# A change to a kernel

A Trainium2 kernel in Tile for eight cores. Each change is traced through the code before it is run; then its result is given, and at the end why.

## The inputs

From the reference program:

~~~python
D_MODEL = 1024
BATCH = 1
SEQ = 512
DEPTH = 1
DA_HEADS = 8
DA_HEAD_DIM = 64
DA_V_DIM = 2 * DA_HEAD_DIM
DA_QK = DA_HEADS * 2 * DA_HEAD_DIM
DA_WIDTH = DA_HEADS * DA_V_DIM
DN_HEADS = 8
DN_KEY_DIM = 128
DN_VAL_DIM = 128
DN_QK = DN_HEADS * DN_KEY_DIM
DN_WIDTH = DN_HEADS * DN_VAL_DIM
DN_CONV = 4
DN_CHUNK = 64
MEM_LEN = 256
CA_HEADS = 4
CA_HEAD_DIM = 256
CA_WIDTH = CA_HEADS * CA_HEAD_DIM
N_BRANCH = 3
BRANCH_WIDTH = 1024
D_FF = 4 * D_MODEL
REL_BUCKETS = 32
REL_MAX_EXACT = 16
REL_MAX_DIST = 128
Q_BLOCK = 128
EPS = 1e-6
IN_SPLITS = (DA_QK, DA_QK, DA_WIDTH,
             DN_QK, DN_QK, DN_WIDTH, DN_WIDTH,
             DN_HEADS, DN_HEADS,
             CA_WIDTH,
             N_BRANCH * D_MODEL)
IN_WIDTH = sum(IN_SPLITS)
SPLIT_IDX = tuple(int(i) for i in np.cumsum(IN_SPLITS)[:-1])
kernel_name = "hybrid_diffattn_gdn_memxattn_gated_merge"
_drawn_inputs = setup_float32
def setup_float32(seed: int = 0) -> dict:
    key = jax.random.key(0)
    ks = jax.random.split(key, 24)
    nrm = jax.random.normal
    f32 = jnp.float32
    return {
        "x": nrm(ks[0], (BATCH, SEQ, D_MODEL), f32),
        "mem": nrm(ks[1], (BATCH, MEM_LEN, D_MODEL), f32),
        "rel_bias": 0.5 * nrm(ks[2], (REL_BUCKETS, DA_HEADS), f32),
        "w_in": nrm(ks[3], (DEPTH, D_MODEL, IN_WIDTH), f32) * D_MODEL ** -0.5,
        "conv_w": nrm(ks[4], (DEPTH, DN_CONV, 2 * DN_QK + DN_WIDTH), f32) * DN_CONV ** -0.5,
        "dn_a_log": jnp.log(jax.random.uniform(ks[5], (DEPTH, DN_HEADS), f32, 1.0, 16.0)),
        "dn_dt_bias": 0.1 * nrm(ks[6], (DEPTH, DN_HEADS), f32),
        "dn_norm_g": 1.0 + 0.1 * nrm(ks[7], (DEPTH, DN_VAL_DIM), f32),
        "da_lambda": 0.1 * nrm(ks[8], (DEPTH, 4, DA_HEAD_DIM), f32),
        "da_subln_g": 1.0 + 0.1 * nrm(ks[9], (DEPTH, DA_V_DIM), f32),
        "mem_norm_g": 1.0 + 0.1 * nrm(ks[10], (DEPTH, D_MODEL), f32),
        "w_mem_kv": nrm(ks[11], (DEPTH, D_MODEL, 2 * CA_WIDTH), f32) * D_MODEL ** -0.5,
        "w_branch": nrm(ks[12], (DEPTH, N_BRANCH, BRANCH_WIDTH, D_MODEL), f32) * BRANCH_WIDTH ** -0.5,
        "w_out": nrm(ks[13], (DEPTH, D_MODEL, D_MODEL), f32) * D_MODEL ** -0.5,
        "ln_mix_pre": 1.0 + 0.1 * nrm(ks[14], (DEPTH, D_MODEL), f32),
        "ln_mix_post": 1.0 + 0.1 * nrm(ks[15], (DEPTH, D_MODEL), f32),
        "ln_ff_pre": 1.0 + 0.1 * nrm(ks[16], (DEPTH, D_MODEL), f32),
        "ln_ff_post": 1.0 + 0.1 * nrm(ks[17], (DEPTH, D_MODEL), f32),
        "w_ff1": nrm(ks[18], (DEPTH, D_MODEL, D_FF), f32) * D_MODEL ** -0.5,
        "w_ff2": nrm(ks[19], (DEPTH, D_FF, D_MODEL), f32) * D_FF ** -0.5,
    }
def setup_float32(seed=0):
    import zlib
    import numpy as np
    out = dict(_drawn_inputs(seed))
    spreads = {}
    factors = {'dn_dt_bias': 36.675,
     'mem_norm_g': 4.746,
     'dn_a_log': 3.177,
     'dn_norm_g': 4.55,
     'da_subln_g': 2.768}
    for name, (base, spread) in spreads.items():
        noise = np.random.default_rng([zlib.crc32(name.encode()), seed]).standard_normal(out[name].shape)
        drawn = base * np.exp(spread * noise) if base else spread * noise
        out[name] = __import__('jax').numpy.asarray(drawn.astype(out[name].dtype))
    for name, factor in factors.items():
        out[name] = (out[name] * factor).astype(out[name].dtype)
    return out
def setup_inputs():
    return {k: jnp.asarray(v).astype(jnp.bfloat16) for k, v in setup_float32(0).items()}
~~~

## The kernel

This version passes the check below. Parts that the changes do not touch are left out, as marked.

~~~python
import math
from contextlib import ExitStack
import numpy as np
import ml_dtypes
import concourse.bass as bass
from concourse import mybir
F32 = mybir.dt.float32
BF = mybir.dt.bfloat16
AF = mybir.ActivationFunctionType
OP = mybir.AluOpType
AX = mybir.AxisListType
ALL8 = ("core_a", "core_b", "hbm")
GROUP = [list(range(8))]
EPS = 1e-6
START_WARM = 40
WARM = 86
WARM_Y = 14
NEG = -1e30
SYNC = mybir.DependencyInfo(mybir.DependencyClass.Sync, mybir.DependencyReason.DATA)
LEVELS = (1, 2, 4, 8, 16, 32, 64)
def input_shard_spec():
    return {
        "rel_bias": (None, ALL8),
        "dn_a_log": (None, ALL8),
        "dn_dt_bias": (None, ALL8),
        "w_ff1": (None, None, ALL8),
    }
def _bucket_of(dist):
    d = np.maximum(dist, 1).astype(np.float32)
    large = 16 + (np.log(d / np.float32(16)) / np.float32(np.log(8.0)) * np.float32(16)).astype(np.int32)
    large = np.minimum(large, 31)
    return np.where(dist < 16, dist, large)
def _consts():
    bf = ml_dtypes.bfloat16
    ident = np.eye(128, dtype=np.float32)
    i = np.arange(128)
    r, c = i[:, None], i[None, :]
    anti = ident[::-1]
    mask_a = np.where(r <= c, 0.0, NEG)
    mask_l = np.where(c < r, 0.0, -NEG)
    lv = []
    for s in LEVELS:
        lv.append(((r // (2 * s) == c // (2 * s)) & ((r // s) % 2 == 1) & ((c // s) % 2 == 0)).astype(np.float32))
    pack = np.concatenate([anti, mask_a, mask_l] + lv, axis=1).astype(bf)
    t = np.arange(640)
    dist = 511 - t
    oh = np.zeros((33, 640), np.float32)
    b = _bucket_of(np.maximum(dist, 0))
    for k in range(640):
        if dist[k] >= 0:
            oh[b[k], k] += 8.0
            oh[31, k] -= 8.0
        else:
            oh[32, k] = NEG
    upper = (r <= c).astype(np.float32)
    return ident.astype(bf), pack, oh.astype(bf), upper
def kernel(tc, ins, outs):
    nc = tc.nc
    V, S, G, PE, SP = nc.vector, nc.scalar, nc.gpsimd, nc.tensor, nc.sync
    ident_np, pack_np, oh_np, upper_np = _consts()
    ident_d = nc.inline_tensor(ident_np, name="c_ident")
    pack_d = nc.inline_tensor(pack_np, name="c_pack")
    oh_d = nc.inline_tensor(oh_np, name="c_oh")
    upper_d = nc.inline_tensor(upper_np, name="c_upper")
    pid = nc.sync.partition_id()
    pidv = nc.vector.partition_id()
    with ExitStack() as ctx:
        wp = ctx.enter_context(tc.tile_pool(name="wp", bufs=1))
        tp = ctx.enter_context(tc.tile_pool(name="tp", bufs=2))
        PSUM = bass.MemoryType.PSUM
        ps = ctx.enter_context(tc.tile_pool(name="ps", bufs=1, space=PSUM))
        p1 = ExitStack()
        sb = p1.enter_context(tc.tile_pool(name="sb", bufs=1))
        def W(shape, name, dt=BF, tag=None):
            return wp.tile(shape, dt, name=name, tag=tag or name)
        def B(shape, name, dt=BF):
            return sb.tile(shape, dt, name=name, tag=name)
        cnt = [0]
        def T(shape, name, dt=F32, bufs=2):
            cnt[0] += 1
            return tp.tile(shape, dt, name=f"{name}_{cnt[0]}", tag=name, bufs=bufs)
        NB = {"pd": 3, "pa": 2, "pw": 1, "pc": 1, "pg": 1}
        def P(shape, dt=F32, tag="pd"):
            cnt[0] += 1
            return ps.tile(shape, dt, name=f"{tag}_{cnt[0]}", tag=tag, bufs=NB[tag])
        ident = W([128, 128], "ident")
        S.dma_start(out=ident[:], in_=ident_d[:, :])
        rows_a = W([8, 128], "rows_a")
        S.dma_start(out=rows_a[:, :], in_=ins["ln_mix_pre"][0].rearrange("(k p) -> k p", p=128))
        x_sb = [W([128, 1024], f"x{t}", tag=f"s{t}") for t in range(4)]
        for t in range(4):
            SP.dma_start(out=x_sb[t][:], in_=ins["x"][0, t * 128:(t + 1) * 128, :])
        rows = W([46, 128], "rows")
        w_in = ins["w_in"][0].rearrange("(k p) n -> p k n", p=128)
        def load_cols(name, off, tag, n=128, mult=128):
            t = W([128, 8, n], name, tag=tag)
            SP.dma_start(out=t[:], in_=w_in[:, :, bass.ds(pid * mult + off, n)])
            return t
        w_k = load_cols("w_k", 4096, "s4")
        wba = W([128, 8, 16], "wba")
        SP.dma_start(out=wba[:], in_=w_in[:, :, 7168:7184])
        wtm = W([128, 8, 130], "wtm", tag="q0")
        SP.dma_start(out=wtm[:, :, 0:128], in_=w_in[:, :, bass.ds(pid * 128 + 2048, 128)])
        SP.dma_start(out=rows[18:30, :],
                     in_=ins["conv_w"][0].rearrange("j (s c) -> (j s) c", s=3)[:, bass.ds(pid * 128, 128)])
        w_q = load_cols("w_q", 3072, "s5")
        w_v = load_cols("w_v", 5120, "s6")
        w_z = load_cols("w_z", 6144, "s11")
        oh = W([33, 640], "oh")
        G.dma_start(out=oh[:], in_=oh_d[:, :])
        rel33 = W([33, 1], "rel33")
        V.memset(rel33[32:33, :], 1.0)
        G.dma_start(out=rel33[0:32, :], in_=ins["rel_bias"][:, :])
        G.dma_start(out=rows[0:8, :], in_=ins["mem_norm_g"][0].rearrange("(k p) -> k p", p=128))
        G.dma_start(out=rows[8:16, :], in_=ins["ln_ff_pre"][0].rearrange("(k p) -> k p", p=128))
        G.dma_start(out=rows[16:17, :], in_=ins["da_subln_g"][:, :])
        G.dma_start(out=rows[17:18, :], in_=ins["dn_norm_g"][:, :])
        G.dma_start(out=rows[30:38, :], in_=ins["ln_mix_post"][0].rearrange("(k p) -> k p", p=128))
        G.dma_start(out=rows[38:46, :], in_=ins["ln_ff_post"][0].rearrange("(k p) -> k p", p=128))
        alog = B([128, 1], "alog")
        G.dma_start(out=alog[:], in_=ins["dn_a_log"][0].partition_broadcast(128))
        dtb = B([128, 1], "dtb")
        G.dma_start(out=dtb[:], in_=ins["dn_dt_bias"][0].partition_broadcast(128))
        upper = B([128, 128], "upper", F32)
        G.dma_start(out=upper[:], in_=upper_d[:, :])
        pack = W([128, 10 * 128], "pack")
        G.dma_start(out=pack[:], in_=pack_d[:, :])
        lamv = W([128, 256], "lamv")
        G.dma_start(out=lamv[:], in_=ins["da_lambda"][0].flatten().partition_broadcast(128))
        w_daq = load_cols("w_daq", 0, "s7")
        w_dak = load_cols("w_dak", 1024, "s8")
        mem_sb = [W([128, 1024], f"mem{t}", tag=f"s{9 + t}") for t in range(2)]
        for t in range(2):
            SP.dma_start(out=mem_sb[t][:], in_=ins["mem"][0, t * 128:(t + 1) * 128, :])
        wm = ins["w_mem_kv"][0].rearrange("(k p) n -> p k n", p=128)
        half_pid = pid // 2
        w_mk = W([128, 8, 256], "w_mk", tag="q1")
        SP.dma_start(out=w_mk[:], in_=wm[:, :, bass.ds(half_pid * 256, 256)])
        w_cq = W([128, 8, 256], "w_cq", tag="q2")
        SP.dma_start(out=w_cq[:], in_=w_in[:, :, bass.ds(half_pid * 256 + 7184, 256)])
        w_mv = W([128, 8, 128], "w_mv", tag="s0")
        SP.dma_start(out=w_mv[:], in_=wm[:, :, bass.ds(pid * 128 + 1024, 128)])
        w_g = [load_cols(f"w_g{i}", 8208 + i * 1024, f"s{1 + i}") for i in range(3)]
        xr = W([64, 1024], "xr", tag="xr")
        SP.dma_start(out=xr[:], in_=ins["x"][0, bass.ds(pid * 64, 64), :])
        wbr = ins["w_branch"][0].rearrange("i (k p) n -> i p k n", p=128)
        w_br = [None, None, None]
        ts = [W([128, 2, 1024], f"w_bra{k}", tag=f"b{k}") for k in range(4)]
        for k in range(4):
            SP.dma_start(out=ts[k][:], in_=wbr[0, :, 2 * k:2 * k + 2, :])
        w_br[0] = [ts[k // 2][:, k % 2, :] for k in range(8)]
        ts = [W([128, 4, 1024], f"w_brc{k}", tag=f"c{k}") for k in range(2)]
        for k in range(4):
            SP.dma_start(out=ts[k // 2][:, 2 * (k % 2):2 * (k % 2) + 2, :], in_=wbr[2, :, 2 * k:2 * k + 2, :])
        w_br[2] = [ts[k // 4][:, k % 4, :] for k in range(8)]
        w_br[1] = []
        for k in range(8):
            t = W([128, 1024], f"w_brb{k}", tag=f"s{4 + k}")
            SP.dma_start(out=t[:], in_=wbr[1, :, k, :])
            w_br[1].append(t[:])
        w_out = W([128, 8, 1024], "w_out")
        w_ov = ins["w_out"][0].rearrange("(k p) n -> p k n", p=128)
        for k in range(0, 8, 2):
            SP.dma_start(out=w_out[:, k:k + 2, :], in_=w_ov[:, k:k + 2, :])
        anti = pack[:, 0:128]
        mask_a = pack[:, 128:256]
        mask_l = pack[:, 256:384]
        lvm = [pack[:, 384 + 128 * i:512 + 128 * i] for i in range(len(LEVELS))]
        S.preload_act_table_set("natural_log_exp_and_others")
        wi = [None]
        def warm(after, n):
            with tc.issue_after(after.ins):
                for _ in range(n):
                    wi[0] = PE.matmul(warm_ps[0][:, 0:128], lhsT=onesb[:], rhs=onesb[:], start=True, stop=True)
        mhalf = W([128, 8], "mhalf", F32)
        V.memset(mhalf[:], -0.5)
        epsb = W([128, 3], "epsb", F32)
        V.memset(epsb[:, 2:3], math.log(EPS))
        V.memset(epsb[:, 0:1], EPS)
        V.memset(epsb[:, 1:2], 4 * EPS)
        ones32 = B([128, 128], "ones32", F32)
        V.memset(ones32[:], 1.0)
        onesb = W([128, 128], "onesb")
        V.memset(onesb[:], 1.0)
        warm_ps = [P([128, 512], tag="pc")]
        for _ in range(START_WARM):
            PE.matmul(warm_ps[0][:, 0:128], lhsT=onesb[:], rhs=onesb[:], start=True, stop=True)
        def rsqrt(out, in_, scale, eps, n, tag="rsq_d"):
            t = T([128, 8], tag)
            V.tensor_scalar(out=t[:, 0:n], in0=in_, scalar1=float(scale), scalar2=float(eps), op0=OP.mult, op1=OP.add)
            return G.tensor_tensor(out=out, in0=t[:, 0:n], in1=mhalf[:, 0:n], op=OP.pow)
        def rsqrt_sum(out, in_, eps):
            n = in_.shape[-1]
            t = T([128, 8], "rsq_s")
            V.tensor_scalar(out=t[:, 0:n], in0=in_, scalar1=eps, scalar2=None, op0=OP.add)
            return G.tensor_tensor(out=out, in0=t[:, 0:n], in1=mhalf[:, 0:n], op=OP.pow)
        def rsqrt_act(out, in_, scale, bias):
            S.activation(out=out, in_=in_, func=AF.Ln, scale=float(scale), bias=bias)
            return S.activation(out=out, in_=out, func=AF.Exp, scale=-0.5)
        pca_ps = P([128, 8], BF, tag="pa")
        PE.transpose(pca_ps[:, :], rows_a[:, :], ident[0:8, 0:8])
        pca = W([128, 8], "pca", F32)
        V.tensor_copy(out=pca[:], in_=pca_ps[:, :])
        ssx = W([128, 4], "ssx", F32)
        rx = W([128, 4], "rx", F32)
        xn = x_sb
        xT = [W([128, 512], f"xT{k}") for k in range(8)]
# ... lines 208 to 222 left out
        S.activation(out=urow[:, 0:512], in_=pr[0:1, :], func=AF.Copy)
        pr = P([128, 128], tag="pa")
        PE.matmul(pr[0:1, :], lhsT=rel33[:], rhs=oh[:, 512:640], start=True, stop=True)
        S.activation(out=urow[:, 512:640], in_=pr[0:1, :], func=AF.Copy)
        R = W([128, 512], "R")
# ... lines 228 to 236 left out
        def proj(w, lo=0, tag="pg", inst=False):
            p = P([128, 512], tag=tag)
            for k in range(8):
                i = PE.matmul(p[:], lhsT=w[:, k, lo:lo + 128], rhs=xT[k][:], start=k == 0, stop=k == 7)
            return (p, i) if inst else p
# ... lines 242 to 247 left out
        V.tensor_copy(out=pcb[:], in_=pcb_ps[:, 0:46])
        V.tensor_copy(out=wtm[:, :, 128:129], in_=wba[:, :, bass.ds(pidv, 1)])
        V.tensor_copy(out=wtm[:, :, 129:130], in_=wba[:, :, bass.ds(pidv + 8, 1)])
# ... lines 251 to 261 left out
        S.activation(out=xc[0][:, 3:515], in_=p[:], func=AF.Copy)
# ... lines 263 to 271 left out
        V.tensor_scalar(out=ba[:, 1, :], in0=ba[:, 1, :], scalar1=dtb[:, 0:1], scalar2=None, op0=OP.add)
        absba = B([128, 8], "absba", F32)
        baf = ba[:].rearrange("p a b -> p (a b)")
        V.scalar_tensor_tensor(out=absba[:], in0=baf, scalar=-1.0, in1=baf, op0=OP.mult, op1=OP.max)
        ealog = B([128, 1], "ealog", F32)
        S.activation(out=ealog[:], in_=alog[:], func=AF.Exp)
        eba = B([128, 8], "eba", F32)
        S.activation(out=eba[:], in_=absba[:], func=AF.Exp, scale=-1.0)
# ... lines 280 to 284 left out
        V.scalar_tensor_tensor(out=lnb[:], in0=ba[:, 0, :], scalar=0.0, in1=lnba[:, 0:4], op0=OP.min, op1=OP.subtract)
        g = B([128, 4], "g", F32)
        V.scalar_tensor_tensor(out=g[:], in0=ba[:, 1, :], scalar=0.0, in1=lnba[:, 4:8], op0=OP.max, op1=OP.add)
        V.tensor_scalar(out=g[:], in0=g[:], scalar1=ealog[:, 0:1], scalar2=-1.0, op0=OP.mult, op1=OP.mult)
# ... lines 289 to 295 left out
        V.tensor_copy(out=gcl[:], in_=gp[:, 0:8])
        gcol, glast = gcl[:, 0:4], gcl[:, 4:8]
        sc_in = B([128, 16], "sc_in", F32)
        V.tensor_copy(out=sc_in[:, 0:8], in_=gcl[:])
        V.tensor_tensor(out=sc_in[:, 8:12], in0=glast, in1=gcol, op=OP.subtract)
        V.tensor_tensor(out=sc_in[:, 12:16], in0=gcol, in1=lnb[:], op=OP.add)
        sce = B([128, 20], "sce", F32)
        S.activation(out=sce[:, 0:16], in_=sc_in[:], func=AF.Exp)
        S.activation(out=sce[:, 16:20], in_=lnb[:], func=AF.Exp)
        e_g, e_last, e_tail, e_bg, beta = (sce[:, 4 * i:4 * i + 4] for i in range(5))
        ngcol = B([128, 4], "ngcol", F32)
        V.tensor_scalar(out=ngcol[:], in0=gcol, scalar1=-1.0, scalar2=None, op0=OP.mult)
# ... lines 308 to 314 left out
        V.tensor_tensor(out=gl[:], in0=gr[:], in1=mask_l.unsqueeze(1).to_broadcast([128, 4, 128]), op=OP.add)
        V.tensor_tensor(out=ga[:], in0=gr[:], in1=mask_a.unsqueeze(1).to_broadcast([128, 4, 128]), op=OP.add)
        e1, e3 = ga, gl
        def bc(a):
            return a.unsqueeze(2).to_broadcast([128, 4, 128])
        hi = []
        def conv(s):
            p = P([128, 4, 128])
            for t in range(4):
                for j in range(4):
                    PE.matmul(p[:, t, :], lhsT=xc[s][:, t * 128 + j:t * 128 + j + 128], rhs=dg[s][:, j, :],
                              start=j == 0, stop=j == 3)
            th = T([128, 4, 128], "th")
            S.activation(out=th[:], in_=p[:], func=AF.Tanh, scale=0.5)
            h = B([128, 4, 128], f"h{s}")
            hi.append(V.scalar_tensor_tensor(out=h[:], in0=th[:], scalar=1.0, in1=p[:], op0=OP.add, op1=OP.mult))
            return h
# ... lines 332 to 346 left out
        def hat(h, i):
            ht = B([128, 4, 128], f"hat{i}")
            V.tensor_tensor(out=ht[:], in0=h[:], in1=bc(rqk[:, i, :]), op=OP.mult)
            return ht
        def tr4(src, name, eng):
            p = P([128, 4, 128], BF)
            for c in range(4):
                PE.transpose(p[:, c, :], src[:, c, :], ident[:])
            o = B([128, 4, 128], name)
            if eng == 0:
                V.tensor_copy(out=o[:], in_=p[:])
            else:
                S.activation(out=o[:], in_=p[:], func=AF.Copy)
            return o
# ... lines 361 to 366 left out
        S.activation(out=xc[2][:, 3:515], in_=p[:], func=AF.Copy)
        hq = conv(1)
        p = proj(w_z, tag="pg")
        S.activation(out=zf[:], in_=p[:], func=AF.Copy)
# ... lines 371 to 383 left out
        V.scalar_tensor_tensor(out=negL[:], in0=p[:], scalar=-1.0, in1=e3[:], op0=OP.mult, op1=OP.mult)
        xi = []
        XX = [B([128, 2, 2, 128], f"XX{h}") for h in range(2)]
        def x_init():
            idb = ident[:].unsqueeze(1).to_broadcast([128, 2, 128])
            for hh in range(2):
                p = P([128, 2, 128])
                for c in range(2):
                    PE.matmul(p[:, c, :], lhsT=nls[0][:, hh * 2 + c, :], rhs=ident[:], start=True, stop=True)
                V.tensor_tensor(out=XX[hh][:, 0], in0=p[:], in1=idb, op=OP.add)
                xi.append(V.tensor_tensor(out=XX[hh][:, 1], in0=nls[0][:, hh * 2:hh * 2 + 2, :], in1=idb, op=OP.add))
# ... lines 395 to 403 left out
        def part(ap, s, odd):
            return ap.rearrange("p c (b two s) -> p (c b) two s", two=2, s=s)[:, :, odd, :]
# ... lines 406 to 433 left out
        V.tensor_scalar(out=nbg[:], in0=e_bg, scalar1=-1.0, scalar2=None, op0=OP.mult)
        hb = B([128, 4], "hb", F32)
        V.tensor_scalar(out=hb[:], in0=beta, scalar1=0.5, scalar2=None, op0=OP.mult)
# ... lines 437 to 455 left out
        V.tensor_tensor(out=aT[:], in0=p[:], in1=e1[:], op=OP.mult)
# ... lines 457 to 466 left out
        def gate(i, tag):
            p = proj(w_g[i], tag=tag)
            last_act.append(S.activation(out=gth[i][:], in_=p[:], func=AF.Tanh, scale=0.5))
# ... lines 470 to 482 left out
        V.tensor_copy(out=sbf[0][:], in_=sp0[:])
        V.tensor_copy(out=sf[:], in_=sp0[:])
# ... lines 485 to 488 left out
        S.activation(out=amT[:], in_=am[:], func=AF.Copy)
# ... lines 490 to 500 left out
        V.tensor_tensor(out=qeT[:], in0=qe[:], in1=qdT[:, 1:4, :], op=OP.add)
        ybT = W([128, 512], "ybT")
        gdn = W([128, 1], "gdn", F32)
        V.tensor_scalar(out=gdn[:], in0=pcb[:, 17:18], scalar1=0.5, scalar2=None, op0=OP.mult)
# ... lines 505 to 509 left out
        S.activation(out=ybT[:], in_=po[:].rearrange("p a b -> p (a b)"), func=AF.Copy)
        gate(0, "pd")
        p1.close()
        late = ctx.enter_context(tc.tile_pool(name="late", bufs=1, reuse_waits="tile"))
        late_tiles = [late.tile([128, 2, 1024], BF, name=f"w2e{i}", tag=f"w2e{i}") for i in range(8)]
        grv = [W([128, 8, 64], f"grv{i}") for i in range(3)]
        yrv = [W([128, 8, 64], f"yrv{i}") for i in range(3)]
        def exchange(pairs, stream=None):
            with tc.collective(replica_groups=GROUP, shared_outs=[dst[:] for _, dst in pairs], sems=len(pairs),
                               stream=stream) as cc:
                for i, (src, dst) in enumerate(pairs):
                    cc.remote_dma_broadcast_einops(dst[:], src[:].rearrange("p (s f) -> p s f", s=8),
                                                   remote_sem=cc.sems[i], rearrange="R p S f -> S p R f")
                for i, (src, dst) in enumerate(pairs):
                    cc.wait_inc(cc.sems[i], 16, acquire=[dst[:]])
        szr = W([128, 8, 64], "szr", tag="hr3")
        def squares(i):
            sq = T([128, 8, 64], "sq", BF)
            return sq, V.tensor_tensor(out=sq[:], in0=yrv[i][:], in1=yrv[i][:], op=OP.mult)
        def head_norm(i, sq, gain, tag, gated=None):
            ss = P([128, 8, 64], tag=tag)
            PE.matmul(ss[:].rearrange("p a b -> p (a b)"), lhsT=onesb[:], rhs=sq[:].rearrange("p a b -> p (a b)"),
                      start=True, stop=True)
            rt = T([128, 8, 64], "th")
            rsqrt_act(rt[:], ss[:], 1.0 / 128, epsb[:, 0:1])
            V.scalar_tensor_tensor(out=yrv[i][:] if gated is None else rt[:], in0=yrv[i][:], scalar=gain[:, 0:1], in1=rt[:],
                                   op0=OP.mult, op1=OP.mult)
            if gated is not None:
                V.tensor_tensor(out=yrv[i][:], in0=rt[:], in1=gated[:], op=OP.mult)
# ... lines 539 to 543 left out
        V.tensor_tensor(out=lam_t[:].rearrange("p (a b) -> p a b", a=2),
                        in0=lamv[:].rearrange("p (a c b) -> p a c b", a=2, c=2)[:, :, 0, :],
                        in1=lamv[:].rearrange("p (a c b) -> p a c b", a=2, c=2)[:, :, 1, :], op=OP.mult)
        V.tensor_reduce(out=lam_s[:], in_=lam_t[:].rearrange("p (a b) -> p a b", a=2), axis=AX.X, op=OP.add)
        lam_e = W([128, 2], "lam_e", F32)
        S.activation(out=lam_e[:], in_=lam_s[:], func=AF.Exp)
        lam_neg = W([128, 1], "lam_neg", F32)
        V.scalar_tensor_tensor(out=lam_neg[:], in0=lam_e[:, 1:2], scalar=-0.2, in1=lam_e[:, 0:1], op0=OP.add,
                               op1=OP.subtract)
# ... lines 553 to 556 left out
        S.activation(out=qz[0:64, 0, :], in_=p[0:64, :], func=AF.Copy)
        S.activation(out=qz[64:128, 1, :], in_=p[64:128, :], func=AF.Copy)
        kda = W([128, 512], "kda")
        p = proj(w_dak, tag="pa")
        S.activation(out=kda[:], in_=p[:], func=AF.Copy)
        yaT = W([128, 512], "yaT")
        gsub = W([128, 1], "gsub", F32)
        V.tensor_scalar(out=gsub[:], in0=pcb[:, 16:17], scalar1=0.8, scalar2=None, op0=OP.mult)
# ... lines 565 to 620 left out
        S.activation(out=mkT[:], in_=p[:], func=AF.Copy)
# ... lines 622 to 626 left out
        S.activation(out=mv[:], in_=p[:], func=AF.Copy)
        cqT = [W([128, 512], f"cqT{j}") for j in range(2)]
        for j in range(2):
            p = proj(w_cq, j * 128)
            S.activation(out=cqT[j][:], in_=p[:], func=AF.Copy)
        da_block(3)
        pn = W([128, 4, 256], "pn")
        def ca_scores(tt):
            p = P([128, 2, 256], tag="pc" if tt == 0 else "pd")
            for j in range(2):
                t = tt * 2 + j
                for kd in range(2):
                    PE.matmul(p[:, j, :], lhsT=cqT[kd][:, t * 128:(t + 1) * 128], rhs=mkT[:, kd, :], start=kd == 0,
                              stop=kd == 1)
            mx = T([128, 2], "mxc")
            V.tensor_reduce(out=mx[:], in_=p[:], axis=AX.X, op=OP.max)
            V.tensor_scalar(out=mx[:], in0=mx[:], scalar1=-0.0625, scalar2=None, op0=OP.mult)
            sm = T([128, 2], "smc")
            pc = T([128, 2, 256], "pc", BF, bufs=1)
            for j in range(2):
                S.activation(out=pc[:, j, :], in_=p[:, j, :], func=AF.Exp, scale=0.0625, bias=mx[:, j:j + 1],
                             accum_out=sm[:, j:j + 1])
            V.reciprocal(out=sm[:], in_=sm[:])
            for j in range(2):
                last = V.tensor_scalar(out=pn[:, tt * 2 + j, :], in0=pc[:, j, :], scalar1=sm[:, j:j + 1], scalar2=None,
                                       op0=OP.mult)
            return last
        ca_scores(0)
        da_block(2)
        pni = ca_scores(1)
        da_block(1)
        with tc.issue_after(pni.ins):
            sqb = squares(1)
        da_block(0)
        pt = P([128, 2, 512], BF, tag="pc")
        for mb in range(2):
            for t in range(4):
                PE.transpose(pt[:, mb, t * 128:(t + 1) * 128], pn[:, t, mb * 128:(mb + 1) * 128], ident[:])
        pcT = W([128, 2, 512], "pcT")
        V.tensor_copy(out=pcT[:, 0], in_=pt[:, 0])
        S.activation(out=pcT[:, 1], in_=pt[:, 1], func=AF.Copy)
        p = P([128, 512], tag="pc")
        for mb in range(2):
            PE.matmul(p[:], lhsT=mv[:, mb, :], rhs=pcT[:, mb, :], start=mb == 0, stop=mb == 1)
        ycT = W([128, 512], "ycT")
        yci = S.activation(out=ycT[:], in_=p[:], func=AF.Copy)
        gate(1, "pg")
        gate(2, "pg")
        with ExitStack() as after:
            for one in last_act:
                after.enter_context(tc.issue_after(one.ins))
            S.preload_act_table_set("natural_log_exp_and_others")
        w1 = [W([128, 512], f"w1_{k}", tag=f"xT{k}") for k in range(8)]
        w2 = [late_tiles[0:4], late_tiles[4:8], [W([128, 2, 1024], f"w2b{k}", tag=f"b{k}") for k in range(4)],
              [W([128, 2, 1024], f"w2q{k}", tag=f"q{k}") for k in range(4)]]
        w2v = ins["w_ff2"][0].rearrange("(r m p) n -> m p r n", p=128, m=4)
        w1v = ins["w_ff1"][0].rearrange("(k p) n -> k p n", p=128)
        paced = []
        def load_w2(i, after=None, js=range(4)):
            for j in js:
                d = SP.dma_start(out=w2[i][j][:], in_=w2v[i, :, 2 * j:2 * j + 2, :])
                first = paced[-2] if len(paced) > 1 else None
                for one in (first, after):
                    if one is not None:
                        tc.add_manual_dep(d.ins, one.ins.name, SYNC, reason="pace of the weight loads")
                paced.append(d)
        load_w2(0, js=(0, 1, 2))
        acc = [None]
        bp = [None] * 3
        def branch(i, halves=1):
            n = 8 // halves
            bp[i] = [P([128, n, 64], tag="pd") for _ in range(halves)]
            for oc in range(8):
                for k in range(8):
                    mi = PE.matmul(bp[i][oc // n][:, oc % n, :], lhsT=w_br[i][k][:, oc * 128:(oc + 1) * 128],
                                   rhs=yrv[i][:, k, :], start=k == 0, stop=k == 7)
                    if i == 2 and oc == 0 and k == 0:
                        load_w2(0, mi, (3,))
                        for kk in range(8):
                            d = SP.dma_start(out=w1[kk][:], in_=w1v[kk])
                            tc.add_manual_dep(d.ins, mi.ins.name, SYNC, reason="weights after the exchange")
                        load_w2(1, mi)
            return mi
        def mixin(i, outs=None):
            t = W([128, 8, 64], f"mixt{i}", F32, tag=("pn", "qz", "pcT")[i])
            n = 8 // len(bp[i])
            for h, p in enumerate(bp[i]):
                sl = slice(n * h, n * h + n)
                V.scalar_tensor_tensor(out=t[:, sl], in0=grv[i][:, sl], scalar=1.0, in1=p[:], op0=OP.add, op1=OP.mult)
                if outs is not None:
                    V.tensor_tensor(out=outs[h][:], in0=acc[0][:, sl], in1=t[:, sl], op=OP.add)
                elif acc[0] is not None:
                    V.tensor_tensor(out=acc[0][:, sl], in0=acc[0][:, sl], in1=t[:, sl], op=OP.add)
            acc[0] = acc[0] or t
        exchange([(gth[0], grv[0]), (gth[1], grv[1]), (ycT, yrv[2]), (gth[2], grv[2]), (yaT, yrv[0])], "y")
        warm_ps[0] = P([128, 512], tag="pa")
        warm(pv[-1], WARM_Y)
        with tc.issue_after(wi[0].ins):
            head_norm(1, sqb[0], gdn, "pg", szr)
        b2 = branch(2)
        mixin(2)
        head_norm(0, squares(0)[0], gsub, "pa")
        branch(1)
        mixin(1)
        branch(0, 2)
        mix = [W([128, 4, 64], f"mix{h}", tag=f"gth{h}") for h in range(2)]
        mixin(0, mix)
        with tc.issue_after(b2.ins):
            xresT = W([128, 8, 64], "xresT")
            xg2 = W([128, 8, 64], "xg2", F32, tag="pack")
            g12 = W([128, 8], "g12", F32)
            G.tensor_tensor(out=g12[:], in0=pcb[:, 30:38], in1=pcb[:, 8:16], op=OP.mult)
            pt = P([128, 8, 64], BF, tag="pg")
            for k in range(8):
                PE.transpose(pt[:, k, :], xr[:, k * 128:(k + 1) * 128], ident[0:64, 0:64])
            S.activation(out=xresT[:], in_=pt[:], func=AF.Copy)
            G.tensor_tensor(out=xg2[:], in0=xresT[:], in1=pcb[:, 8:16].unsqueeze(2).to_broadcast([128, 8, 64]), op=OP.mult)
        def bk(a):
            return a.unsqueeze(1).to_broadcast([128, 8, 64])
        def gk(lo):
            return pcb[:, lo:lo + 8].unsqueeze(2).to_broadcast([128, 8, 64])
        def tok_ssq(src):
            sq = T([128, 8, 64], "sq", BF)
            pp_ = P([128, 64], tag="pw")
            for h in range(2):
                in_ = src[h][:] if isinstance(src, list) else src[:, 4 * h:4 * h + 4]
                S.activation(out=sq[:, 4 * h:4 * h + 4], in_=in_, func=AF.Square)
                for k in range(4 * h, 4 * h + 4):
                    i = PE.matmul(pp_[:], lhsT=onesb[:], rhs=sq[:, k, :], start=k == 0, stop=k == 7)
            return pp_, i
        po = [P([128, 4, 64], tag=t) for t in ("pc", "pg")]
        for kh in range(2):
            for oc in range(8):
                for k in range(4):
                    PE.matmul(po[oc // 4][:, oc % 4, :], lhsT=w_out[:, 4 * kh + k, oc * 128:(oc + 1) * 128],
                              rhs=mix[kh][:, k, :], start=kh == 0 and oc % 4 == 0 and k == 0,
                              stop=kh == 1 and oc % 4 == 3 and k == 3)
        pp_, si = tok_ssq(po)
        r1 = T([128, 64], "rr")
        rsqrt_act(r1[:], pp_[:], 1.0 / 1024, epsb[:, 1:2])
        og = T([128, 8, 64], "th")
        for h in range(2):
            sl = slice(4 * h, 4 * h + 4)
            V.tensor_tensor(out=og[:, sl], in0=po[h][:], in1=g12[:, sl].unsqueeze(2).to_broadcast([128, 4, 64]), op=OP.mult)
        n2 = [W([128, 2, 64], f"n2_{q}") for q in range(4)]
        for q in range(4):
            sl = slice(2 * q, 2 * q + 2)
            with tc.issue_after(n2i.ins) if q else ExitStack():
                V.tensor_tensor(out=og[:, sl], in0=og[:, sl], in1=r1[:].unsqueeze(1).to_broadcast([128, 2, 64]), op=OP.mult)
            n2i = V.tensor_tensor(out=n2[q][:], in0=og[:, sl], in1=xg2[:, sl], op=OP.add)
        n2r = [W([128, 8, 128], f"n2r{q}", tag=f"s{q}") for q in range(4)]
        hid = [W([128, 512], f"hid{m}", tag=("kda", "mkT", "R", "vda")[m]) for m in range(4)]
        hidr = [W([128, 8, 64], f"hidr{m}", tag=("cqT0", "cqT1", "hr2", "hr3")[m]) for m in range(4)]
        with tc.collective(replica_groups=GROUP, shared_outs=[t[:] for t in n2r], sems=4) as cc:
            for q in range(4):
                cc.remote_dma_broadcast_einops(n2r[q][:], n2[q][:].rearrange("p k t -> p (k t)"), remote_sem=cc.sems[q],
                                               repeat="R p f -> S p R f")
            for q in range(4):
                cc.wait_inc(cc.sems[q], 16, acquire=[n2r[q][:]])
        warm_ps[0] = P([128, 512], tag="pa")
        warm(si, WARM)
        pm = [P([128, 512], tag="pd" if m < 3 else "pg") for m in range(4)]
        for ks in ((0, 1), (2, 3), (4, 5, 6, 7)):
            for m in range(4):
                for k in ks:
                    mi = PE.matmul(pm[m][:], lhsT=w1[k][:, m * 128:(m + 1) * 128],
                                   rhs=n2r[k // 2][:, :, k % 2 * 64:(k % 2 + 1) * 64], start=k == 0, stop=k == 7)
                    if m == 0 and k == 0:
                        load_w2(2, mi)
                        load_w2(3, mi)
        for m in range(4):
            rl = T([128, 512], "rl", BF)
            S.activation(out=rl[:], in_=pm[m][:], func=AF.Relu)
            V.tensor_tensor(out=hid[m][:], in0=rl[:], in1=rl[:], op=OP.mult)
        hg = W([128, 8, 64], "hg", F32, tag="pcT")
        with tc.issue_after(n2i.ins):
            for h in range(2):
                sl = slice(4 * h, 4 * h + 4)
                V.tensor_tensor(out=hg[:, sl], in0=po[h][:], in1=gk(30)[:, sl], op=OP.mult)
        hres = W([128, 8, 64], "hres", BF, tag="qz")
        V.tensor_tensor(out=hg[:], in0=hg[:], in1=bk(r1[:]), op=OP.mult)
        V.tensor_tensor(out=hres[:], in0=hg[:], in1=xresT[:], op=OP.add)
        def tok_ssq_col(src):
            sq = T([128, 8, 64], "sq", BF)
            pp_ = P([64, 8], tag="pw")
            for h in range(2):
                in_ = src[h][:] if isinstance(src, list) else src[:, 4 * h:4 * h + 4]
                S.activation(out=sq[:, 4 * h:4 * h + 4], in_=in_, func=AF.Square)
                for k in range(4 * h, 4 * h + 4):
                    PE.matmul(pp_[:, 0:1], lhsT=sq[:, k, :], rhs=onesb[:, 0:1], start=k == 0, stop=k == 7)
            return pp_
        def to_tokens(src):
            pt = P([64, 4, 128], BF)
            for oc in range(4):
                PE.transpose(pt[:, oc, :], src[:, oc, :], ident[:])
            return pt[:].rearrange("p a b -> p (a b)")
        pp_ = tok_ssq_col(hres)
        e2 = W([64, 1], "e2", F32)
        S.activation(out=e2[:], in_=pp_[:, 0:1], func=AF.Ln, scale=1.0 / 1024, bias=epsb[0:64, 0:1])
        S.activation(out=e2[:], in_=e2[:], func=AF.Exp, scale=2.0, bias=epsb[0:64, 2:3])
        hrt = [W([64, 512], f"hrt{h}", tag=f"b{h}_") for h in range(2)]
        with tc.collective(replica_groups=GROUP, shared_outs=[h[:] for h in hidr], sems=4) as cc:
            for m in range(4):
                cc.remote_dma_broadcast_einops(hidr[m][:], hid[m][:].rearrange("p (s f) -> p s f", s=8),
                                               remote_sem=cc.sems[m], rearrange="R p S f -> S p R f")
            for m in range(4):
                cc.wait_inc(cc.sems[m], 16, acquire=[hidr[m][:]])
        pf = [P([128, 4, 64], tag="pa") for _ in range(2)]
        for m, halves in ((0, (range(8),)), (1, (range(8),)), (2, (range(8),)), (3, (range(4), range(4, 8)))):
            for ocs in halves:
                for k in range(8):
                    for oc in ocs:
                        PE.matmul(pf[oc // 4][:, oc % 4, :], lhsT=w2[m][k // 2][:, k % 2, oc * 128:(oc + 1) * 128],
                                  rhs=hidr[m][:, k, :], start=m == 0 and k == 0 and oc % 4 == 0,
                                  stop=m == 3 and k == 7 and oc % 4 == 3)
        for h in range(2):
            V.tensor_copy(out=hrt[h][:], in_=to_tokens(hres[:, 4 * h:4 * h + 4]))
        pp_ = tok_ssq_col(pf)
        r3 = T([64, 1], "r3")
        V.scalar_tensor_tensor(out=r3[:], in0=pp_[:, 0:1], scalar=1.0 / 1024, in1=e2[:], op0=OP.mult, op1=OP.add)
        S.activation(out=r3[:], in_=r3[:], func=AF.Ln)
        S.activation(out=r3[:], in_=r3[:], func=AF.Exp, scale=-0.5)
        fin = [W([64, 512], f"fin{h}", tag=("yaT", "ycT")[h]) for h in range(2)]
        finr = [W([64, 8, 512], f"finr{h}", tag=f"c{h}") for h in range(2)]
        pts = []
        for h in range(2):
            fg = T([128, 4, 64], "ft", BF)
            V.tensor_tensor(out=fg[:], in0=pf[h][:], in1=gk(38)[:, 4 * h:4 * h + 4], op=OP.mult)
            pts.append(to_tokens(fg))
        for h in range(2):
            V.scalar_tensor_tensor(out=fin[h][:], in0=pts[h], scalar=r3[:, 0:1], in1=hrt[h][:], op0=OP.mult, op1=OP.add)
        with tc.collective(replica_groups=GROUP, shared_outs=[t[:] for t in finr], sems=2) as cc:
            for h in range(2):
                cc.remote_dma_broadcast_einops(finr[h][:], fin[h][:], remote_sem=cc.sems[h], repeat="R p f -> S p R f")
            for h in range(2):
                cc.wait_inc(cc.sems[h], 16, acquire=[finr[h][:]])
        ov = outs[0][0].rearrange("(r t) (h f) -> h t r f", t=64, h=2)
        SP.dma_start(out=ov[0], in_=finr[0][:])
        S.dma_start(out=ov[1], in_=finr[1][:])
~~~

## The check

Each version is built for the chip and then run in the instruction-level simulator with its race detector on. The run must end, and the outputs must be finite and agree with the reference within bounds. A version can fail by a data race, a semaphore race, a deadlock, NaN or inf, wrong values, a read of memory that it has not written, or a refusal by the build. The simulator fills memory that was never written with NaN and refuses most reads of bytes that still belong to an earlier tile. Tile gives a tile its slot at its first write; tiles of one tag take their slots in the order in which the code first writes them, while other ready work may be reordered; a deadlock over slots is found when the kernel is built.

## Change 1, to the kernel above

~~~diff
--- before.py
+++ after.py
@@ -4,6 +4,7 @@
 import ml_dtypes
 import concourse.bass as bass
 from concourse import mybir
+from concourse.libnrt import PhysicalAddress, get_dma_mask_from_physical, logical_to_physical_core_id
 F32 = mybir.dt.float32
 BF = mybir.dt.bfloat16
 AF = mybir.ActivationFunctionType
@@ -856,10 +857,18 @@
         for h in range(2):
             V.scalar_tensor_tensor(out=fin[h][:], in0=pts[h], scalar=r3[:, 0:1], in1=hrt[h][:], op0=OP.mult, op1=OP.add)
         with tc.collective(replica_groups=GROUP, shared_outs=[t[:] for t in finr], sems=2) as cc:
-            for h in range(2):
-                cc.remote_dma_broadcast_einops(finr[h][:], fin[h][:], remote_sem=cc.sems[h], repeat="R p f -> S p R f")
-            for h in range(2):
-                cc.wait_inc(cc.sems[h], 16, acquire=[finr[h][:]])
+            for arm in tc.SwitchCoreId([mybir.EngineType.Pool]):
+                rank = arm.logical % 8
+                phys = [logical_to_physical_core_id((arm.logical - rank + r) % 128, arm.node_id_4, trn_type="TRN2")
+                        for r in range(8)]
+                root = PhysicalAddress.from_phys(phys[0], node_id=arm.node_id_4)
+                masks = [get_dma_mask_from_physical(p, phys[0]) for p in phys]
+                for h in range(2):
+                    cc.remote_dma(finr[h][:, rank, :], fin[h][:], remote_sem=cc.sems[h], pid=root.pnc, routing_id=root.rid,
+                                  dma_engine_mask=masks[rank])
+                if rank == 0:
+                    for h in range(2):
+                        cc.wait_inc(cc.sems[h], sum(bin(m).count("1") for m in masks), acquire=[finr[h][:]])
         ov = outs[0][0].rearrange("(r t) (h f) -> h t r f", t=64, h=2)
         SP.dma_start(out=ov[0], in_=finr[0][:])
         S.dma_start(out=ov[1], in_=finr[1][:])
~~~

### Trace

1. The hunks in order.
   - Import hunk: brings in `PhysicalAddress`, `get_dma_mask_from_physical` and `logical_to_physical_core_id`. It touches no buffer.
   - Final collective, send side: two `remote_dma_broadcast_einops` calls per core become, inside a per-core switch on Pool, two `remote_dma` calls into `finr[h][:, rank, :]` at an address built from `phys[0]`. It touches `fin0/1` (tags yaT, ycT), `finr0/1` (tags c0, c1) and `cc.sems[0..1]`.
   - Final collective, wait side: `wait_inc(cc.sems[h], 16, acquire=...)` on every core becomes a wait under `if rank == 0`, with a count summed over the masks.
   - The two output DMAs after the collective are unchanged context: `in_=finr[0][:]` and `in_=finr[1][:]`.

2. Shapes of the new send. `fin[h]` is [64, 512] in bf16, 1024 bytes per partition. `finr[h]` is [64, 8, 512], 8192 bytes per partition, so `finr[h][:, rank, :]` is [64, 512] at byte offset 1024*rank. Rank 0 covers bytes 0..1023, rank 3 covers 3072..4095, and rank 7 covers 7168..8191. The eight slices are disjoint and cover the tile. Partitions sit in dim 0 on both sides and the innermost run is contiguous. No index leaves the tile, and no two senders write the same byte.

3. Layout against the consumer. `ov` is `"(r t) (h f) -> h t r f"` with t=64 and h=2, giving [64, 8, 512] for each h, and axis r is the token block of 64. The removed broadcast used `"R p f -> S p R f"`, sender R landing at index R on axis 1. The new code puts sender `rank` there too. With a correct `rank`, the root holds exactly the same `finr` as before. `rank = arm.logical % 8` agrees with `GROUP = [list(range(8))]` and with the `pid` that picks `xr`'s 64 tokens, provided the group is a block of eight aligned logical cores.

4. Who receives? The destination comes from `root = PhysicalAddress.from_phys(phys[0], ...)`, with `pid=root.pnc, routing_id=root.rid`. `phys` is built for r = 0..7 from `(arm.logical - rank + r) % 128`. For logical 0, phys[0] is core 0; for logical 3, `3 - 3 + 0 = 0`; for logical 7, `7 - 7 + 0 = 0`. All eight senders therefore name the same core. In every arm, both h = 0 and h = 1 go to the root alone. Nothing in the hunk sends to ranks 1..7.

5. Semaphores at the root. Question: can the wait be met early or never? Sender r posts on `cc.sems[h]` through the engines in `masks[r]`, and the root waits for `sum(bin(m).count("1") for m in masks)`, which is the sum over the same eight masks. If each engine in a mask posts one increment, the count is met exactly when all eight transfers have posted. The Trainium skill's page on DMA bandwidth and descriptors explains completion as a count of the engines that take part, and warns that only the full count means the data has landed. The root waits for the full sum, not a partial one. Each h has its own semaphore, so the two transfers do not fill each other's count. The helper's mask values are unseen, but the sum follows them, whatever they are. This closes for the root.

6. Semaphores on the other cores. With rank 1..7 the arm issues two `remote_dma` calls and no wait. `cc.sems[h]` on those cores is not incremented either, because every increment goes with the transfer to the root. No wait there can hang, and no wait there can be met by a wrong increment. The outgoing increments are remote. Deadlock does not follow from the printed lines.

7. Source lifetime. `fin` occupies yaT and ycT, whose earlier contents were the sources of exchange "y". No later tile in the printed code reuses those tags, so a late read of `fin` by the new transfer meets no overwrite. `fin[h]` is written by `scalar_tensor_tensor` before the collective, and the send reads it as a Tile operand. This closes.

8. Destination lifetime. `finr{h}` takes tag `c{h}`, after `w_brc{h}`, which is [128, 4, 1024] in bf16: 4*1024*2 = 8192 bytes, the same size as `finr`. The last readers of `w_brc` are the matmuls of `branch(2)`. The collective still lists `shared_outs=[t[:] for t in finr]`, so its readiness exchange still covers the tiles at the root before a peer writes. No unordered write at the root is visible.

9. Now the reads after the collective. They are `SP.dma_start(out=ov[0], in_=finr[0][:])` and `S.dma_start(out=ov[1], in_=finr[1][:])`. They stand outside `for arm in tc.SwitchCoreId(...)` and outside `if rank == 0`, so all eight cores issue them. Question: who wrote `finr` on each core before this read?
   - Core 0: eight senders, 8 * 1024 = 8192 bytes on 64 partitions, waited for and acquired. Complete.
   - Core 3: by step 4 no sender names it. Its own send goes to core 0's slice 3, and its own `finr[0][:, 3, :]` is not filled either. No byte is written.
   - Core 7: the same, zero of 8192 bytes per partition.

10. What do those bytes hold on cores 1..7? The slot of tag c0 last held `w_brc0`, filled by `SP.dma_start(out=ts[k // 2][:, ...], in_=wbr[2, ...])`; c1 held `w_brc1`. The read of [64, 8, 512] covers the full 8192 bytes of partitions 0..63, all of them branch weights from an earlier tile. Could `shared_outs` alone count as a write on each core? It names the destinations of the collective; the data comes from the transfers, and the acquisition is the `acquire=[finr[h][:]]` argument of `wait_inc`. Those cores execute no such instruction, because it is under `if rank == 0`. So on seven cores the output DMA reads bytes that still belong to the earlier tile, which the stated check refuses.

11. Does the order of the DMAs matter? On cores 1..7 no ordering helps, since no write exists to be ordered. If such a read were let through, those cores would copy finite bf16 branch weights into their `outs[0]`, and the result would be wrong there rather than NaN. Whether the comparison uses every core's output or only one core's is not shown, but the refused read comes before any comparison.

12. Remaining places. The switch names Pool only, and the sends and wait are issued from it; the skill does not say how the builder treats a collective whose wait is in one arm, so a refusal at build is possible but not shown. The new calls have no PSUM operand and add no tile, so space is unchanged.

13. Weighing. Root-side shapes, slices, counts and lifetimes close. The fault certain on every schedule is the unconditional read of `finr` on ranks 1..7, where no core writes it and where the slot still carries `w_brc`. It precedes a wrong-value comparison. A build objection to the unequal arms ranks below it, and a pass would need the simulator to treat `shared_outs` as the write and the check to look at the root alone. The forecast is a refused read of an earlier tile's data at the output DMAs of the non-root cores.

Verdict before the run: it reads memory that it has not written, or goes out of bounds (chance of passing: 20 in 100).

### Result

The version read memory that it had not written, or went out of bounds.

~~~text
concourse.bass_interp.WorkerFailure: Worker process crashed during simulation: 6 (exit code 1), 8 (exit code 1)
Worker 6 raised RuntimeError: Attempt to read data for sbuf tensor finr1_2106 (id: 291) accessed memory that's potentially conflicting with
- w_brc1_188 (line 76, id: 42)
(The other workers' errors are in this exception's `raised`, and on stderr.)
~~~

## Trying a fix

Steps 9 and 10 found it. The message's `finr1_2106` is the source of the output DMA `ov[1]`, and `w_brc1_188` is the earlier tile on tag c1. Only rank 0 receives, so both stores, `finr[0]` included, must run on rank 0 alone.

~~~diff
--- before.py
+++ after.py
@@ -871,4 +871,6 @@
                         cc.wait_inc(cc.sems[h], sum(bin(m).count("1") for m in masks), acquire=[finr[h][:]])
         ov = outs[0][0].rearrange("(r t) (h f) -> h t r f", t=64, h=2)
-        SP.dma_start(out=ov[0], in_=finr[0][:])
-        S.dma_start(out=ov[1], in_=finr[1][:])
+        for arm in tc.SwitchCoreId([mybir.EngineType.Pool]):
+            if arm.logical % 8 == 0:
+                for h in range(2):
+                    G.dma_start(out=ov[h], in_=finr[h][:])
~~~

Ranks 1 to 7 no longer read `finr`, and rank 0's stores read the acquired `finr` after the first switch's join, so they wait for the summed mask counts. Pool issues them because the switch names Pool. No space is added. The main risk is that the check compares `outs[0]` of every core, which seven cores now leave unwritten. Empty arms and the mask count are smaller risks. Chance of passing: 66 in 100.

The patched version passed the check.

The pass confirms that the refused reads are gone and that the check passes although seven cores leave `outs[0]` unwritten, so it likely compares rank 0's alone; it was not run on a chip. The patch cures the fault and keeps the gather to the root. It gives up the other ranks' stores and the separate issue from SP and Activation. "must run on rank 0 alone" is too strong: filling `finr` on the other cores would also make their reads legal.

## Why change 1 failed

The stated check decides the case: it refuses most reads of bytes that still belong to an earlier tile, these output DMAs' among them. On the seven cores that receive nothing, the join pads the announced count, and padding brings no data. Before the change, `repeat="R p f -> S p R f"` pushed to all eight. On a chip the failing version would have those seven store old weights, leaving rank 0's result alone; not run.

The trace in hindsight. The forecast was right, by the right cause. Steps 4 and 9 decided it.

Step 6 is false at "`cc.sems[h]` on those cores is not incremented either": the join pads the other arms up to rank 0's count, and the output DMAs, after the join, wait for it.

Step 12 is false at "the sends and wait are issued from it": `wait_inc` executes nothing by default, it only declares a count. Step 10's "Those cores execute no such instruction" holds, but the reason it gives, `if rank == 0`, does not: rank 0 executes none either.

The failing run settles two doubts: `shared_outs` did not count as a write, and the builder accepted the unequal arms.

Step 5 assumed one increment per mask engine; the patched version keeps that count and passes.

To carry over. When a broadcast to all cores becomes a send to one root, list every read of the destination outside the root's arm and name, for each other core, the write that fills it; a padded count at the join brings no data.
